# A change to a kernel

A Trainium2 kernel in Tile. Each change is traced through the code before it is run; then its result is given, and at the end why.

## The inputs

From the reference program:

~~~python
D_MODEL = 1024
BATCH = 1
SEQ = 1024
DEPTH = 1
HEAD_DIM = 64
Q_BLOCK = 128
EPS = 1e-6
NEG = -1e30
FORCE_SCORE = 1e4
SB_HEADS = 8
SB_W = SB_HEADS * HEAD_DIM
NSA_HEADS = 8
NSA_GROUPS = 2
NSA_HPG = NSA_HEADS // NSA_GROUPS
NSA_W = NSA_HEADS * HEAD_DIM
NSA_KV_W = NSA_GROUPS * HEAD_DIM
CMP_LEN = 32
CMP_STRIDE = 16
SEL_BLOCK = 64
SEL_TOPN = 4
WINDOW = 256
HGRN_HEADS = 4
HGRN_DK = 128
HGRN_DV = 128
HGRN_K_W = HGRN_HEADS * HGRN_DK
HGRN_V_W = HGRN_HEADS * HGRN_DV
HGRN_CHUNK = 64
N_BRANCH = 3
IN_SPLITS = (SB_W, SB_W, SB_W, NSA_W, 6 * NSA_KV_W, 3 * NSA_HEADS, HGRN_K_W, HGRN_K_W, HGRN_V_W, HGRN_V_W, N_BRANCH * D_MODEL)
IN_WIDTH = sum(IN_SPLITS)
PEER_HEADS = 8
PEER_NKEYS = 128
PEER_EXPERTS = PEER_NKEYS * PEER_NKEYS
PEER_TOPK = 16
PEER_QDIM = 128
PEER_TOK_CHUNK = 128
kernel_name = "hybrid_sb_nsa_hgrn2_peer"
_drawn_inputs = setup_inputs
def setup_inputs(seed: int = 0) -> dict:
    key = jax.random.key(seed)
    ks = jax.random.split(key, 20)
    f32 = jnp.float32
    nrm = lambda k, shape, s: jax.random.normal(k, shape, dtype=f32) * s
    L, D = DEPTH, D_MODEL
    return {
        "x": nrm(ks[0], (BATCH, SEQ, D), 1.0),
        "norm_mix": 1.0 + nrm(ks[1], (L, D), 0.02),
        "norm_ffn": 1.0 + nrm(ks[2], (L, D), 0.02),
        "w_in": nrm(ks[3], (L, D, IN_WIDTH), D ** -0.5),
        "nsa_w_cmp_k": nrm(ks[4], (L, CMP_LEN * HEAD_DIM, HEAD_DIM), (CMP_LEN * HEAD_DIM) ** -0.5),
        "nsa_w_cmp_v": nrm(ks[5], (L, CMP_LEN * HEAD_DIM, HEAD_DIM), (CMP_LEN * HEAD_DIM) ** -0.5),
        "nsa_cmp_pe": nrm(ks[6], (L, CMP_LEN, HEAD_DIM), 0.1),
        "hgrn_norm": 1.0 + nrm(ks[7], (L, HGRN_V_W), 0.02),
        "hgrn_lower_bounds": nrm(ks[8], (L, HGRN_K_W), 0.1),
        "w_branch_sb": nrm(ks[9], (L, SB_W, D), SB_W ** -0.5),
        "w_branch_nsa": nrm(ks[10], (L, NSA_W, D), NSA_W ** -0.5),
        "w_branch_hgrn": nrm(ks[11], (L, HGRN_V_W, D), HGRN_V_W ** -0.5),
        "w_out": nrm(ks[12], (L, D, D), 0.5 * D ** -0.5),
        "peer_w_q": nrm(ks[13], (L, D, PEER_HEADS * PEER_QDIM), D ** -0.5),
        "peer_sub_keys": nrm(ks[14], (L, 2, PEER_NKEYS, PEER_QDIM // 2), (PEER_QDIM // 2) ** -0.5),
        "peer_u": nrm(ks[15], (L, PEER_EXPERTS, D), D ** -0.5),
        "peer_v": nrm(ks[16], (L, PEER_EXPERTS, D), (PEER_HEADS * PEER_TOPK) ** -0.5),
        "norm_final": 1.0 + nrm(ks[17], (D,), 0.02),
    }
def setup_inputs(seed=0):
    import zlib
    import numpy as np
    out = dict(_drawn_inputs(seed))
    spreads = {}
    factors = {'norm_mix': 6.514,
     'norm_ffn': 64.0,
     'nsa_cmp_pe': 32.329,
     'hgrn_norm': 22.961,
     'norm_final': 8.267}
    for name, (base, spread) in spreads.items():
        noise = np.random.default_rng([zlib.crc32(name.encode()), seed]).standard_normal(out[name].shape)
        drawn = base * np.exp(spread * noise) if base else spread * noise
        out[name] = jnp.asarray(drawn.astype(out[name].dtype))
    for name, factor in factors.items():
        out[name] = (out[name] * factor).astype(out[name].dtype)
    return out
~~~

## The kernel

This version passes the check below. Parts that the changes do not touch are left out, as marked.

~~~python
# ... lines 1 to 3 stand in the diff
import numpy as np
import concourse.bacc as bacc
import concourse.bass as bass
import concourse.tile as tile
from concourse import mybir
from concourse._compat import with_exitstack
F32 = mybir.dt.float32
F16 = mybir.dt.float16
BF16 = mybir.dt.bfloat16
I32 = mybir.dt.int32
U32 = mybir.dt.uint32
U8 = mybir.dt.uint8
AF = mybir.ActivationFunctionType
ALU = mybir.AluOpType
AX = mybir.AxisListType
# ... lines 19 to 24 stand in the diff
T = 1024
D = 1024
TH = 512
NEGB = -(2.0 ** 100)
LOG_EXP = "natural_log_exp_and_others"
SW, SH, SH2, SM_ = 2.0 ** 9, 2.0 ** 6, 2.0 ** 3, 2.0 ** 3
SO = (2.0 ** 5, 2.0 ** 4, 2.0)
PS = 1.0 / (SW * SH)
EPS = 1e-6
SGT, SA = 2.0 ** 10, 2.0 ** 4
NEXP = 16384
TOPK = 16
SLOPES = [2.0 ** -(h + 1) for h in range(8)]
B_SBQ, B_SBK, B_SBV, B_NQ, B_NKV, B_NG = 0, 4, 8, 12, 16, 22
B_HQ, B_HF, B_HI, B_HG, B_MG, B_WO, B_PQ = 23, 27, 31, 35, 39, 63, 71
NBLK = 79
class Part:
    def __init__(self, i, t0, n):
        self.i, self.t0, self.n = i, t0, n
        self.nt, self.ti0 = n // 128, t0 // 128
        self.first, self.last = t0 == 0, t0 + n == T
# ... lines 46 to 50 left out
class Pool:
    caps, held, given, made, slots, labels, low = {}, {}, {}, {}, {}, {}, set()
    def __init__(self, pool, name, bufs):
        self.pool, self.name, self.bufs = pool, name, bufs
    def tile(self, shape, dt, tag=None, name=None, bufs=None):
        kw = {} if tag is None else {"tag": tag}
        if bufs is not None:
            kw["bufs"] = bufs
        key = self.name, tag
        made = Pool.made.setdefault(key, [])
        if key in Pool.slots:
            kw = {"tag": f"{tag}.{Pool.slots[key][len(made)]}", "bufs": 1}
        t = self.pool.tile(shape, dt, name=name, **kw)
        tag = t.tensor.tag if hasattr(t, "tensor") else t.tag
        Pool.caps[tag] = kw.get("bufs") or self.bufs
        Pool.held[tag] = self.name
        Pool.given[key] = tag
        made.append(t.tensor.name if hasattr(t, "tensor") else t.name)
        return t
EARLY, LATE = ("per", "w2", "ps_z", "ps_tr", "ps_ov"), ("late", "ps_a")
WIN = 2 ** 13 / 2.4
SEM = {"DVE": 24.0, "ACT": 23.0, "POOL": 259.0, "SP": 17.0, "PE": 46.0}
# ... lines 73 to 78 left out
ENGINES = {mybir.EngineType.PE: "PE", mybir.EngineType.DVE: "DVE", mybir.EngineType.Activation: "ACT", mybir.EngineType.Pool: "POOL", mybir.EngineType.SP: "SP"}
def free_mask(ap, sz, known={}):
    key = (sz, *(tuple(x) for x in ap))
    if key not in known:
        m = (1 << max(1, sz // 2)) - 1
        for s, c in reversed(ap):
            if s and c > 1:
                st, blk, n, res, pos = max(1, abs(s) * sz // 2), m, 1, 0, 0
                while c:
                    if c & 1:
                        res |= blk << (pos * st)
# ... lines 90 to 92 left out
                m = res
        known[key] = m
    return known[key]
class Op:
    def __init__(self, ins, k):
        self.ins, self.k, self.name, self.eng, self.kind = ins, k, ins.name, ENGINES[ins.engine], type(ins).__name__
        self.dma = self.kind == "InstDMACopy"
        self.func = getattr(ins, "func", None)
        self.outs = [self.access(x) for x in ins.outs if getattr(x, "bass_ap", None) is not None]
        self.reads = [self.access(x) for x in ins.ins if getattr(x, "bass_ap", None) is not None]
        self.done, self.order = set(), set()
        self.rank = float(k)
        self.cost()
    def access(self, x):
        b = x.bass_ap
        t, sz, ap = b.tensor, mybir.dt.size(x.dtype), [list(y) for y in x.ap]
        dram = bass.MemoryType.DRAM in str(getattr(t, "space", bass.MemoryType.DRAM))
# ... lines 110 to 114 left out
    def cost(self):
# ... lines 116 to 118 left out
        psum = any(bass.MemoryType.PSUM in str(getattr(a[0], "space", "")) for a in acc)
        half = all(a[2] == 2 for a in acc)
        i = self.ins
        if self.dma:
            self.busy, self.lag = {"SP": 440.0 if self.reads[0][2] == 4 else 372.0, "ACT": 384.0, "POOL": 1325.0}[self.eng], 0.0
            o, r = self.outs[0], self.reads[0]
            if self.eng == "POOL":
# ... lines 126 to 132 left out
        elif self.eng == "PE":
            wide = self.reads[-1][1][-1][1] if not self.outs else self.outs[0][1][0][1]
            if self.reads[0][2] == 4:
                self.busy = 109.0 * n / 128 if i.is_transpose else max(117.0 if wide <= 64 else 223.0, 1.682 * n)
                if i.is_transpose:
                    self.busy = 109.0 if n >= 128 else 83.0
            else:
                self.busy = max(117.0 if "float16" in str(i.ins[0].dtype) and "bf" not in str(i.ins[0].dtype) else 80.0, 0.4235 * n) if n <= 128 else 0.4235 * n
            self.lag = self.busy + 177
        elif self.eng == "ACT":
            if self.kind == "InstLoadActFuncSet":
                self.busy, self.lag = 1290.0, 1290.0
            else:
                self.busy = (52.0 if psum else 98.0) + ((180.0 if n < 1024 else 92.0) if len(self.outs) > 1 else 0.0) + 0.832 * n
                self.lag = self.busy + 115
        elif self.eng == "DVE":
            fast = not psum and (half or (self.kind in ("InstMemset", "InstTensorCopy", "InstTensorScalarPtr") and sum(1 for a in self.reads if math.prod([c for _, c in a[1][1:]]) > 1) <= 1))
            self.busy = 68 + (0.521 if fast else 1.042) * n
            if self.kind in ("InstMatchReplace", "InstMaxIndex"):
                self.busy += 52 if n >= 128 else 40
            elif self.kind == "InstTensorScalarPtr" and n == 1024 and len(self.outs) == 1 and self.outs[0][2] == 4:
                self.busy += 60
            elif getattr(i, "is_tensor_tensor_scan", False):
                self.busy = 60 + 2.083 * n
            elif self.kind == "InstTensorTensor" and n in (120, 128) and acc[0][1][0][1] == 64:
                self.busy = 365.0
            elif self.kind == "InstTensorReduce" and n == 320:
                self.busy = 613.0
            self.lag = self.busy + 92
        else:
            self.busy, self.lag = 32 + 0.83 * n, 106 + 0.83 * n
# ... lines 164 to 168 left out
            r *= c
        return r
def counted(instructions):
    return [i for i in instructions if type(i).__name__ not in ("BassTilePoolBoundary", "InstRegisterMove")]
def program(instructions, manual):
    ops = [Op(i, k) for k, i in enumerate(counted(instructions))]
    index = {o.name: o.k for o in ops}
    hist, users, first, last, seen = {}, {}, {}, {}, {}
    def hits(a, b):
        if a[0] == "G":
            return a[1] < b[2] and b[1] < a[2]
        return a[0] < b[1] and b[0] < a[1] and (a[2] & b[2]) != 0
    for o in ops:
        k, todo = o.k, []
        for a, w in [(a, True) for a in o.outs] + [(a, False) for a in o.reads]:
            t, ap, sz, dram, lo, p0, f0 = a
            if not hasattr(t, "tag"):
                continue
            if t.name.startswith("d_G"):
                c = lo // 128 % 32
                box = ("G", c, c + 1 if any(s == 128 * 32 * 128 and n > 1 for s, n in ap) else c + 16)
            else:
                box = (p0, p0 + ap[0][1], free_mask(ap[1:], sz) << (f0 * sz // 2))
            todo.append((t, box, w))
        for t, box, w in todo:
            for b, j, wj in hist.setdefault(t.name, []):
                if (w or wj) and j != k and hits(b, box):
                    p = ops[j]
                    if p.eng == o.eng and not p.dma and (o.eng == "PE" or (w and not wj)):
                        o.order.add(j)
                    else:
                        o.done.add(j)
        for t, box, w in todo:
            h = hist[t.name]
            if w and box[0] != "G":
                h[:] = [x for x in h if x[1] == k or not (x[0][0] >= box[0] and x[0][1] <= box[1] and x[0][2] & ~box[2] == 0)]
            h.append((box, k, w))
            u = users.setdefault(t.name, [])
            if not u or u[-1] != k:
                u.append(k)
            if t.name not in first:
                first[t.name] = (k, t.tag)
            elif first[t.name][0] != k:
                o.order.add(first[t.name][0])
        outs, ins = {t.name for t, _, w in todo if w}, {t.name for t, _, w in todo if not w}
        for nm in outs | ins:
            if (nm, o.eng) in last:
                o.order.add(last[nm, o.eng])
        for nm in outs:
            o.order.update(seen.pop((nm, o.eng), ()))
            last[nm, o.eng] = k
        for nm in ins - outs:
            seen.setdefault((nm, o.eng), []).append(k)
        o.order.discard(k)
        o.tiles = outs | ins
    lead, follows = {}, {}
    for a, b in manual:
        if a in index and b in index:
            o, p = ops[index[a]], ops[index[b]]
            o.order.add(p.k)
            if o.eng == p.eng == "ACT" and p.func in (AF.Sigmoid, AF.Gelu) and (o.kind == "InstLoadActFuncSet" or o.func == AF.Sigmoid):
# ... lines 230 to 232 left out
                group = {h} | {m for m, x in lead.items() if x == h}
                ops[h].done |= o.done - group
    for o in ops:
        o.order -= o.done
    queues = {}
    for nm, (k, tag) in first.items():
        if tag in Pool.caps and Pool.held[tag] != "drm":
            queues.setdefault(tag, []).append(nm)
    return ops, users, {nm: f[0] for nm, f in first.items()}, queues, follows
def list_schedule(prog):
    ops, users, first, queues, follows = prog
    n = len(ops)
    E = ("DVE", "ACT", "POOL", "SP", "PE")
    wait = [0] * n
    after_done, after_start, allocs = [[] for _ in ops], [[] for _ in ops], [[] for _ in ops]
    for o in ops:
        wait[o.k] += len(o.done) + len(o.order)
        for j in o.done:
            after_done[j].append(o.k)
        for j in o.order:
            after_start[j].append(o.k)
    early, late = set(), []
    for tag, q in queues.items():
        for j, nm in enumerate(q):
            allocs[first[nm]].append((tag, j))
            if Pool.held[tag] in EARLY:
                early.update(users[nm])
            elif Pool.held[tag] in LATE:
                late.append(first[nm])
    for k in late:
        wait[k] += 1
    left = {nm: len(u) for nm, u in users.items()}
    tag_of = {nm: tag for tag, q in queues.items() for nm in q}
    slots = {tag: [(0.0, s) for s in range(Pool.caps[tag])] for tag in queues}
    slot_of, parked = {}, {tag: {} for tag in queues}
    nxt = {tag: 0 for tag in queues}
    emptied, early_left, early_end = {}, [len(early)], [0.0]
    ready_at, begun, ended = [0.0] * n, [None] * n, [None] * n
    pend, avail = {e: [] for e in E}, {e: [] for e in E}
    free, idle, lock = {e: 0.0 for e in E}, {e: True for e in E}, {e: None for e in E}
    order = {e: [] for e in E}
    events, now, table = [], [0.0], [0]
    state, busy = [1.0], {}
    def pace(w):
        while len(state) <= w:
            b = busy.get(len(state) - 1, 0.0) / WIN
            state.append((0.5 if b < COLD else 1.0) if state[-1] == 1.0 else (1.0 if b >= WARM else 0.5))
        return state[w]
    def work_end(t, d):
        while True:
            w = int((t + 1e-6) // WIN)
            f, end = pace(w), (w + 1) * WIN
            if (end - t) * f >= d:
                return t + d / f
            d, t = d - (end - t) * f, end
    def count_busy(a, b):
        while a < b - 1e-9:
            w = int((a + 1e-6) // WIN)
            x = min(b, (w + 1) * WIN)
            busy[w] = busy.get(w, 0.0) + x - a
            a = max(x, a + 1e-3)
    flows, clock = {"POOL": [], "SP": [], "ACT": []}, [0.0]
    def flow_next():
        act = [q for q in flows.values() if q and q[0][2] <= clock[0] + 1e-6]
        na = min([q[0][2] for q in flows.values() if q and q[0][2] > clock[0] + 1e-6], default=1e18)
        return min(clock[0] + min(q[0][0] for q in act) * len(act), na) if act else na
    def flow_to(t):
        while True:
            act = [q for q in flows.values() if q and q[0][2] <= clock[0] + 1e-6]
            na = min([q[0][2] for q in flows.values() if q and q[0][2] > clock[0] + 1e-6], default=1e18)
            if not act:
                if na <= t:
                    clock[0] = na
                    continue
# ... lines 307 to 318 left out
    def full(e):
        return len(lanes[e]) >= LANES and ended[lanes[e][-LANES]] is None
    def less(k, t):
        wait[k] -= 1
        ready_at[k] = max(ready_at[k], t)
        if not wait[k]:
            e = ops[k].eng
            heapq.heappush(pend[e], (ready_at[k], ops[k].rank, k))
            if idle[e]:
                heapq.heappush(events, (max(now[0], free[e]), 1, E.index(e)))
    tags = list(queues)
    def place(tag, j, t, e):
        if j == nxt[tag]:
            for f, s in sorted(slots[tag], reverse=True):
                if f + (SEM[e] if f else 0.0) <= t + 1e-6:
                    return f, s
        return None
    def take(k, t):
        got = []
        for tag, j in allocs[k]:
            p = place(tag, j, t, ops[k].eng)
            if p is None:
                soon = [f + SEM[ops[k].eng] for f, _ in slots[tag] if f + SEM[ops[k].eng] > t + 1e-6]
# ... lines 342 to 344 left out
            got.append((tag, j, p))
        for tag, j, p in got:
            slots[tag].remove(p)
            slot_of[queues[tag][j]] = p[1]
# ... lines 349 to 351 left out
    def wake(tag, t):
        k = parked[tag].pop(nxt[tag], None)
        if k is not None:
            e = ops[k].eng
            heapq.heappush(avail[e], (ops[k].rank, k))
            if idle[e]:
                heapq.heappush(events, (max(t, free[e]), 1, E.index(e)))
    def finish(k, t):
        ended[k] = t
        if ops[k].dma:
            for e in ("SP", "ACT", "POOL"):
                if idle[e]:
                    heapq.heappush(events, (max(now[0], free[e]) + SEM[e], 1, E.index(e)))
        for j in after_done[k]:
            less(j, t + SEM[ops[j].eng])
        for nm in ops[k].tiles:
            left[nm] -= 1
            emptied[nm] = max(emptied.get(nm, 0.0), t)
            if not left[nm] and nm in tag_of:
                tag = tag_of[nm]
                slots[tag].append((emptied[nm], slot_of[nm]))
                heapq.heappush(events, (t + min(SEM.values()), 2, tags.index(tag)))
        if k in early:
            early_left[0] -= 1
            early_end[0] = max(early_end[0], t)
            if not early_left[0]:
                for j in late:
                    less(j, early_end[0] + SEM[ops[j].eng])
    def issue(e, k, t):
        o = ops[k]
        dur, lag = o.busy, o.lag
        if e == "ACT":
            if o.kind == "InstLoadActFuncSet":
                if table[0] == 0:
                    dur = lag = 0.0
                table[0] = 0
            elif TABLE.get(o.func, table[0]) != table[0]:
                t += 1290
                table[0] = TABLE[o.func]
        begun[k] = t
        order[e].append(k)
        if e == "PE":
            end = work_end(t, dur)
            count_busy(t, end)
            free[e] = end
            finish(k, work_end(t, lag))
        else:
            free[e] = t + dur
            if o.dma:
                flow_to(t)
                lanes[e].append(k)
                flows[e].append([o.work, k, t + LAND[e]])
# ... lines 404 to 408 left out
    def turn(e, t):
        if t < free[e] - 1e-9:
            idle[e] = False
            heapq.heappush(events, (free[e], 1, E.index(e)))
            return
        while pend[e] and pend[e][0][0] <= t + 1e-9:
# ... lines 415 to 417 left out
        if k is not None:
            if (ops[k].rank, k) not in avail[e]:
# ... lines 420 to 423 left out
            avail[e].remove((ops[k].rank, k))
            heapq.heapify(avail[e])
            tag = take(k, t)
            if tag is not None:
# ... lines 428 to 430 left out
        else:
            held = []
            while avail[e]:
                p, k = heapq.heappop(avail[e])
                soon = [x for x in pend[e] if x[1] < p and x[0] <= t + HOLD * ops[k].busy] if HOLD and e in HOLDS and pend[e] and pend[e][0][0] <= t + HOLD * ops[k].busy else []
                if ops[k].dma and full(e):
                    held.append((p, k))
                elif soon:
# ... lines 439 to 444 left out
                else:
                    tag = take(k, t)
                    if tag is None:
# ... lines 448 to 452 left out
        if k is None:
# ... lines 454 to 459 left out
        heapq.heappush(events, (free[e], 1, E.index(e)))
    for k in range(n):
        if not wait[k]:
            heapq.heappush(pend[ops[k].eng], (0.0, ops[k].rank, k))
    for e in E:
        heapq.heappush(events, (0.0, 1, E.index(e)))
    while True:
        te, td = events[0][0] if events else 1e18, flow_next()
        if min(te, td) > 1e17:
            break
        if td <= te:
            flow_to(td)
            continue
        t, what, x = heapq.heappop(events)
        now[0] = max(now[0], t)
        if what == 2:
            wake(tags[x], t)
        elif what:
            turn(E[x], t)
        else:
# ... lines 480 to 485 stand in the diff
    V, S, G, P = nc.vector, nc.scalar, nc.gpsimd, nc.tensor
    cst = Pool(ctx.enter_context(tc.tile_pool(name="cst", bufs=1)), "cst", 1)
    sm = Pool(ctx.enter_context(tc.tile_pool(name="sm", bufs=2)), "sm", 2)
    hpl = Pool(ctx.enter_context(tc.tile_pool(name="hpl", bufs=1)), "hpl", 1)
    gat = Pool(ctx.enter_context(tc.tile_pool(name="gat", bufs=1)), "gat", 1)
    drm = Pool(ctx.enter_context(tc.tile_pool(name="drm", bufs=1, space=bass.MemoryType.DRAM)), "drm", 1)
    htp = Pool(ctx.enter_context(tc.tile_pool(name="htp", bufs=2)), "htp", 2)
    wpl = Pool(ctx.enter_context(tc.tile_pool(name="wpl", bufs=2)), "wpl", 2)
    w4 = Pool(ctx.enter_context(tc.tile_pool(name="w4", bufs=4)), "w4", 4)
    wk = Pool(ctx.enter_context(tc.tile_pool(name="wk", bufs=1)), "wk", 1)
    ps_mm = Pool(ctx.enter_context(tc.tile_pool(name="ps_mm", bufs=2, space=PSUM)), "ps_mm", 2)
    mix = ExitStack()
    per = Pool(mix.enter_context(tc.tile_pool(name="per", bufs=1)), "per", 1)
    w2 = Pool(mix.enter_context(tc.tile_pool(name="w2", bufs=1)), "w2", 1)
    ps_z = Pool(mix.enter_context(tc.tile_pool(name="ps_z", bufs=ZB, space=PSUM)), "ps_z", ZB)
    ps_tr = Pool(mix.enter_context(tc.tile_pool(name="ps_tr", bufs=TB, space=PSUM)), "ps_tr", TB)
    ps_ov = mix.enter_context(tc.tile_pool(name="ps_ov", bufs=6 - ZB - TB, space=PSUM))
    mixing = [True]
    manual = []
    def keep(ins):
        i = ins.ins if hasattr(ins, "ins") else ins
        manual.append((i.name, next(j.name for j in reversed(nc.cur_bb.bb.instructions) if j is not i and j.engine == i.engine)))
    def log_exp():
        i = S.preload_act_table_set(LOG_EXP)
        if len(nc.cur_bb.bb.instructions) > 40:
            keep(i)
    def load(t, src):
        nc.sync.dma_start(t, src)
        return t
    def W4(name, shape=(128, 1024), dt=F32):
        return w4.tile(list(shape), dt, tag="w4", name=name)
    def W2(name, shape=(128, 512), dt=F32, tag="at", bufs=AT):
        return (wk if tag in ("at", "pre", "sg") else w2).tile(list(shape), dt, tag=tag, name=name, bufs=bufs)
    def PT(shape, name):
        if mixing[0]:
            return ps_tr.tile(list(shape), F32, tag="tr", name=name)
        return ps_mm.tile(list(shape), F32, tag="mm", name=name)
    def PRE(name, pt):
        return W2(name, (128, pt.n), tag="pre", bufs=3)
    def WT(name, pt, c, shape=(128, 1024), dt=F32):
        return wk.tile(list(shape), dt, tag=f"o{c}", name=name, bufs=1) if pt.last else W4(name, shape, dt)
    def SM(name, shape, dt=F32, bufs=None):
        return sm.tile(list(shape), dt, tag="sm" + name.split("_")[0], name=name, bufs=bufs)
# ... lines 529 to 605 left out
    def split(hi, lo, src, scale):
        S.activation(hi, src, AF.Copy, scale=scale)
        V.scalar_tensor_tensor(lo, in0=src, scalar=scale, in1=hi, op0=ALU.mult, op1=ALU.subtract)
# ... lines 609 to 626 left out
    def load_w(blk, name, pt, br=False):
        nk = 4 if br else 8
        w = wpl.tile([128, 2, nk, 128], F16, tag="wp", name=f"w_{name}", bufs=WB)
        key = (br, blk)
        if pt.first:
            raw = gat.tile([128, nk, 128], F32, tag="rows", name=f"wr_{name}", bufs=RB)
            nc.sync.dma_start(raw, (a["wbr"] if br else a["wblk"])[blk])
            split(w[:, 0], w[:, 1], raw, SW)
            d_w[key] = dram(f"dw{int(br)}_{blk}", (128, 2, nk, 128), F16)
            nc.sync.dma_start(d_w[key], w)
        else:
            nc.sync.dma_start(w, d_w[key])
# ... lines 639 to 663 left out
    def norm_rows(xt, gname, nm, ht=None):
        ht = W4(f"ht_{nm}") if ht is None else ht
# ... lines 666 to 685 left out
    class Piece:
        def __init__(self, fn, after=-10, before=1 << 30, deps=(), vector=False):
            self.fn, self.after, self.before, self.deps, self.done, self.vector = fn, after, before, list(deps), False, vector
            self.label = None
        def ready(self, t):
            return self.after <= t - 4 and all(d.done or d.ready(t) for d in self.deps)
        def emit(self, t):
            if not self.done:
                for d in self.deps:
                    d.emit(t)
                assert self.after <= t - 4
                self.done = True
                n = len(nc.cur_bb.bb.instructions)
                self.fn()
                if self.label:
                    for ins in nc.cur_bb.bb.instructions[n:]:
                        Pool.labels[ins.name] = self.label
    def norm_pieces(pt):
        nm = f"n{pt.i}"
# ... lines 705 to 720 left out
        if pt.first:
            return [both] + [lambda tl=tl, kk=kk: norm_cols(ht[tl], *hTs[pt.i], tl, kk, SH, f"{nm}_{tl}") for tl in range(pt.nt) for kk in range(2)]
        fns = []
        for tl in range(pt.nt):
            fns.append(lambda tl=tl: rows(tl))
            fns += [lambda tl=tl, kk=kk: norm_cols(ht[tl], *hTs[pt.i], tl, kk, SH, f"{nm}_{tl}") for kk in range(2)]
        return fns
    def sb_pieces(p, pt, st):
        nm = f"sb{p}_{pt.i}"
        o0, o1 = T - pt.t0 - pt.n, T - pt.t0
        def keep(t, d):
            if not pt.first:
                nc.sync.dma_start(t[:, o1:T], d[:, o1:T])
            if not pt.last:
# ... lines 735 to 754 left out
    def sb_items(p, pt, st):
        nm = f"sb{p}_{pt.i}"
        res = []
        def chunk(tl, hh, c0, c1, W):
# ... lines 759 to 786 left out
            def values():
                if tl == 0 and hh == 0 and c0 == 0:
                    st["ov"] = ps_ov.tile([128, 4, 128], F32, tag="ov", name=f"ov_{nm}")
                for c in range(0, n, 128):
                    vb = r0 + c0 + c
                    P.matmul(st["ov"][:, tl, b:b + 64], x["aT"][:, c:c + 128], st["v"][:, vb + b:vb + b + 64], start=(c0 + c == 0), stop=(c0 + c == W - 128))
            return [logits, weights, turned, values]
        for tl in range(pt.nt):
            W = 128 * (pt.ti0 + tl + 1)
            for hh in range(2):
                for c0 in range(0, W, 512):
                    res.append(chunk(tl, hh, c0, min(W, c0 + 512), W))
# ... lines 799 to 805 left out
        res.append([None, None, out, out2])
        return res
    def nsa_kv_pieces(pt, st):
        t0, n = pt.t0, pt.n
        nm = f"ns{pt.i}"
        np_ = n // 16
        c0, c1 = 0 if pt.first else t0 // 16 - 1, (t0 + n) // 16 - 1
# ... lines 813 to 828 left out
        def pieces(which):
# ... lines 830 to 840 left out
            if pt.first:
# ... lines 842 to 847 left out
            if not pt.last:
# ... lines 849 to 876 left out
    def nsa_items(g, tl, pt, st, kv):
        gn = f"ns{pt.i}g{g}"
        ti = pt.ti0 + tl
# ... lines 880 to 884 left out
        def c_logits():
            if tl == 0:
                st["og"] = W2(f"og_{gn}", (128, pt.nt, 256), tag="og", bufs=1)
            ct = load(SM(f"ct_{tn}", [128, 64], bufs=1), a["c_cmp"][ti])
# ... lines 889 to 902 left out
        def c_norm():
            s, zs = x["s"], x["zs"]
            V.reciprocal(zs, zs)
            if ti == 0:
                V.tensor_scalar(zs, zs, rowv, None, op0=ALU.mult)
            V.tensor_tensor(s, s, zs.unsqueeze(2).to_broadcast([128, 4, 64]), op=ALU.mult)
        def c_select():
            imp = SM(f"imp_{tn}", [128, 16])
            s1 = x["s1"]
            win = bass.AP(tensor=s1.tensor, offset=s1.offset, ap=[list(s1.ap[0]), [4, 16], [1, 5], [64, 4]])
            V.tensor_reduce(imp, win, axis=AX.XY, op=ALU.add)
            V.tensor_tensor(imp, imp, forced[:, ti, :], op=ALU.max)
# ... lines 915 to 921 left out
        def c_rows():
            tr = ps_tr.tile([128, 128], F32, tag="tr", name=f"trs_{tn}")
            P.transpose(tr[0:32, :], x["sel"], ident)
            V.scalar_tensor_tensor(qh[64:81, :, ts], in0=base[:, 0:128].unsqueeze(1).to_broadcast([17, 4, 128]), scalar=base[:, 128 + ti:129 + ti], in1=tr[0:17, :].unsqueeze(1).to_broadcast([17, 4, 128]), op0=ALU.add, op1=ALU.add)
# ... lines 926 to 931 left out
        def c_values():
            ovc = ps_ov.tile([128, 4, 64], F32, tag="ov", name=f"ovc_{tn}")
# ... lines 934 to 937 left out
        res = [[c_logits, c_norm, c_turn, c_values], [None, c_select, None, None], None, [None, None, None, c_rows]]
        sums = {}
        def head(br, i):
            lo = max(0, ti - 2) if br == 2 else 0
            W = (ti - lo + 1) * 128
# ... lines 943 to 948 left out
            def logits():
# ... lines 950 to 954 left out
                for c, (c0, c1) in enumerate(cs):
# ... lines 956 to 964 left out
                    else:
                        last = c1 == W
                        P.matmul(zv, qh[:, i, ts], ksel[0:81, g, c0:c1], start=True, stop=not last)
                        if last:
# ... lines 969 to 972 left out
                    y["e"].append(e)
# ... lines 974 to 978 left out
            def turned():
                y["eT"] = []
                for (c0, c1), e in zip(cs, y["e"]):
# ... lines 982 to 987 left out
                    y["eT"].append(eT)
            def values():
                if i == 0:
                    sums["ob"] = ps_ov.tile([128, 4, 64], F32, tag="ov", name=f"ob_{bn}")
                ob = sums["ob"]
                for (c0, c1), eT in zip(cs, y["eT"]):
                    for c in range(c0, c1, 128):
                        P.matmul(ob[:, i, :], eT[:, c - c0:c - c0 + 128], vt[:, (lo + c // 128) % vt.shape[1], g * 64:(g + 1) * 64], start=(c == 0), stop=(c == W - 128))
                if i < 3:
                    return
                zz = sums[br]
                rz = SM(f"rz_{bn}", [128, 4])
                if nz == 1:
                    V.reciprocal(rz, zz[:, :, 0])
                else:
                    V.tensor_reduce(rz, zz, axis=AX.X, op=ALU.add)
                    V.reciprocal(rz, rz)
                V.tensor_tensor(rz, rz, kv["gts"][:, tl, :].rearrange("p (h c) -> p h c", c=3)[:, 4 * g:4 * g + 4, br], op=ALU.mult)
                t = W2(f"ob_{bn}")[:, 0:256].rearrange("p (h d) -> p h d", h=4)
                V.tensor_tensor(t, ob, rz.unsqueeze(2).to_broadcast([128, 4, 64]), op=ALU.mult)
                V.tensor_tensor(oa(), oa(), t, op=ALU.add)
            return [logits, weights, turned, values]
        res[2] = head(2, 0)
        for br, i in ((2, 1), (2, 2), (2, 3), (1, 0), (1, 1), (1, 2), (1, 3)):
            res.append(head(br, i))
        if tl == pt.nt - 1:
# ... lines 1014 to 1019 left out
            res.append([None, None, None, lambda: (out(0), out(1))])
        return res
    def hg_pieces(h, pt, st):
        nm = f"hg{h}_{pt.i}"
# ... lines 1024 to 1038 left out
    def hg_items(h, pt, st):
        nm = f"hg{h}_{pt.i}"
# ... lines 1041 to 1072 left out
        def level(lv):
# ... lines 1074 to 1084 left out
            def products():
                raw = st["raw"]
                kq = bass.AP(tensor=raw.tensor, offset=raw.offset, ap=[list(raw.ap[0]), [2 * w, ns], [n + w, 2], [1, w]])
# ... lines 1088 to 1114 left out
        def state():
            b, q, iv = x["b"], st["raw"][:, 1], st["iv"]
            x["ov"] = ov = ps_ov.tile([128, TH], F32, tag="ov", name=f"ov_{nm}")[:, 0:n]
# ... lines 1118 to 1134 left out
            V.tensor_tensor(sq, sq, x["ov"], op=ALU.mult)
# ... lines 1136 to 1146 left out
    def sigmoids(hg, mg, ng):
# ... lines 1148 to 1152 left out
        if ng:
            work.append((ng["gts"], ng["gts"]))
        if mg:
            work.append((mg[0]["mg"], mg[0]["mg"]))
# ... lines 1157 to 1164 left out
    def tail_pieces(pt):
# ... lines 1166 to 1180 left out
        def wo(j):
            if j == 0:
                both = htp.tile([128, pt.nt, D], F32, tag="hT", name=f"x2_{pt.i}") if pt.last else None
                st["x2"] = [load(both[:, tl] if pt.last else W4(f"x2_{pt.i}_{tl}"), a["x"][pt.t0 + tl * 128:pt.t0 + (tl + 1) * 128, :]) for tl in range(pt.nt)]
# ... lines 1185 to 1207 left out
        rest.append(lambda: wo2(7))
# ... lines 1209 to 1211 left out
    def score_pieces(pt, st):
        def pq(h):
            if h == 0:
                both = WT(f"ts{pt.i}", pt, 2, (128, 2, pt.nt, 8, 2, 16))
                st["ts"], st["ti"] = both[:, 0], both[:, 1].bitcast(U32)
# ... lines 1217 to 1219 left out
        def pq2(h):
# ... lines 1221 to 1224 left out
            four = [(zs[:, tl, x * 128:x * 128 + 128], sv[:, tl, x * 128:x * 128 + 128], st["ts"][:, tl, h, x, :], st["ti"][:, tl, h, x, :]) for tl in range(pt.nt) for x in range(2)]
# ... lines 1226 to 1239 left out
    def route(pt, tile_no, ts_, ti_, gate):
        nm = f"rt{tile_no}"
        fa, fb, ua = W2(f"fa_{nm}"), W2(f"fb_{nm}"), W2(f"ua_{nm}", dt=U32)
        best = fa[:, 0:128].rearrange("p (h k) -> p h k", h=8)
# ... lines 1244 to 1249 left out
        for h0 in (0, 4):
# ... lines 1251 to 1255 left out
            four = [(cand[:, h - h0, :], best[:, h, :], pos[:, h, :]) for h in range(h0, h0 + 4)]
# ... lines 1257 to 1268 left out
        V.tensor_tensor(mb, best, best[:, :, 0:1].to_broadcast([128, 8, 16]), op=ALU.subtract)
# ... lines 1270 to 1306 left out
    def rows(name):
        return gat.tile([128, D], F32, tag="rows", name=name, bufs=RB)
    taken = [0, None]
    def late_rows(name):
        j = taken[0] % (RB + 6)
        taken[0] += 1
        j -= RB - 1
        if j < 0:
            return rows(name)
        if j >= 4:
            return wk.tile([128, D], F32, tag=f"o{j - 4}", name=name, bufs=1)
        if j % 2 == 0:
            taken[1] = htp.tile([128, 2, D], F32, tag="hT", name=f"rr_{name}")
        return taken[1][:, j % 2]
    ring = []
    turn_ = [0, 0]
    def ring_rows(name):
        if not ring:
            ring.append(per.tile([128, 2, D], F32, tag="stage", name="xrows"))
        j = turn_[0] % (RB + 1) - RB + 1
        turn_[0] += 1
        return rows(name) if j < 0 else ring[0][:, j]
    def branch_rows(name):
        j = turn_[1] % (RB + 2) - RB + 1
        turn_[1] += 1
        return rows(name) if j < 0 else wk.tile([128, D], F32, tag=f"o{j}", name=name, bufs=1)
# ... lines 1333 to 1339 stand in the diff
    load_ = {"DVE": 0.0, "PE": 0.0}
    def account():
        ins = nc.cur_bb.bb.instructions
        for i in ins[seen[0]:]:
            if i.engine == mybir.EngineType.DVE:
                load_["DVE"] += 0.06 + max([math.prod([x[1] for x in o.ap[1:]]) for o in [*i.outs, *i.ins] if len(getattr(o, "ap", ())) > 1] or [0]) / 960.0
            elif i.engine == mybir.EngineType.PE:
                load_["PE"] += math.prod([x[1] for x in i.outs[0].ap[1:]]) / 2400.0 * (4 if i.ins[0].dtype == F32 else 1)
        seen[0] = len(ins)
    gathered = []
    def gather_tile(ti):
        h2 = load(rows(f"gh2_{ti}"), d_h2[ti])
        idx = load(gat.tile([128, 128], I32, tag="gidx", name=f"gidx_{ti}", bufs=1), d_idx[ti])
        gate = load(gat.tile([128, 128], F32, tag="ggate", name=f"ggate_{ti}", bufs=2), d_gate[ti])
        hpre = gat.tile([128, 128], F32, tag="hpre", name=f"hpre_{ti}", bufs=1)
        G.memset(hpre, 0.0)
        act = gat.tile([128, 128], F32, tag="act", name=f"act_{ti}", bufs=1)
        for c in range(128):
            ur = home(ti, False, c)(f"u{ti}_{c}")
            G.indirect_dma_start(out=ur, out_offset=None, in_=a["peer_u"], in_offset=bass.IndirectOffsetOnAxis(ap=idx[:, c:c + 1], axis=0))
            gathered.append(V.scalar_tensor_tensor(ur, in0=ur, scalar=1.0, in1=h2, op0=ALU.mult, op1=ALU.mult, accum_out=hpre[:, c:c + 1]))
# ... lines 1361 to 1365 left out
        acc = load(rows(f"gacc_{ti}"), d_x2[ti])
        for c in range(128):
            vr = home(ti, True, c)(f"v{ti}_{c}")
            G.indirect_dma_start(out=vr, out_offset=None, in_=a["peer_v"], in_offset=bass.IndirectOffsetOnAxis(ap=idx[:, c:c + 1], axis=0))
            gathered.append(V.scalar_tensor_tensor(acc, in0=vr, scalar=act[:, c:c + 1], in1=acc, op0=ALU.mult, op1=ALU.add))
        with tc.high_priority():
            log_exp()
        y = rms_scale(acc, f"fin{ti}", rows(f"sqf{ti}"), "g")
        gf = load(rows(f"gf{ti}"), a["norm_final"].to_broadcast([128, D]))
        V.scalar_tensor_tensor(acc, in0=acc, scalar=y, in1=gf, op0=ALU.mult, op1=ALU.mult)
        nc.sync.dma_start(out[ti * 128:(ti + 1) * 128, :], acc)
    found = {}
    ROUTE_STEPS = 11
    def routes(pt, tl, tsa, tia):
        ti = pt.ti0 + tl
        gate = SM(f"gate_{ti}", [128, 8, 16], bufs=2)
        af, bf = yield from route(pt, ti, tsa[:, tl], tia[:, tl], gate)
        gate = gate.rearrange("p h k -> p (h k)")
        if pt not in DENSE:
            idx = SM(f"idx_{ti}", [128, 128], I32, bufs=1)
            V.scalar_tensor_tensor(af, in0=af, scalar=128.0, in1=bf, op0=ALU.mult, op1=ALU.add)
            V.tensor_copy(idx, af)
            nc.sync.dma_start(d_idx[ti], idx)
            nc.sync.dma_start(d_gate[ti], gate)
            return
        found[ti] = (af, bf, gate)
    def keep_route(ti):
        tr = ps_tr.tile([128, 3, 128], F32, tag="tr", name=f"trr_{ti}")
        for i, t in enumerate(found[ti]):
            P.transpose(tr[:, i, :], t, ident)
        i, c = ti // 2, ti % 2 * 128
# ... lines 1397 to 1403 left out
    NI = 128
# ... lines 1405 to 1425 left out
    items, start, end = [], {}, {}
    state = {}
    def put(key, its):
        start[key] = len(items)
        items.extend(its)
        end[key] = len(items) - 1
# ... lines 1432 to 1442 left out
    def chain(fns, after=-100, before=1 << 30, deps=(), vector=False, to=None):
        res = []
        for fn in fns:
            p = Piece(fn, after, before, list(deps) + res[-1:], vector)
            res.append(p)
        (pieces if to is None else to).extend(res)
        return res
    def at(pt, r, kind, table, other=-10):
        i = pt.i * 4 + r
        return table.get((i // 4, i % 4, kind), other)
    N = len(items)
    later = gather_tile(1)
    norms, gates, rests, routed = {}, {}, {}, {}
    for pt in PARTS:
# ... lines 1457 to 1459 left out
        kv = chain(nsa_kv_pieces(pt, state[i, "kv"]), at(pt, -1, "ns", end), start[i, 0, "ns"], here)
        for r in range(4):
            hg, ns, sb = (state[i, r, k] for k in ("hg", "ns", "sb"))
            if r in (0, 2):
                chain(nsa_q_pieces(r // 2, pt, ns), at(pt, r - 1, "ns", end), start[i, r, "ns"], here)
            sbp = sb_pieces(r, pt, sb)
            chain(sbp[1:2], at(pt, r - 2, "sb", end), start[i, r, "sb"], here)
            chain(sbp[0:1] + sbp[2:], at(pt, r - 1, "sb", end), start[i, r, "sb"], here)
            ripe = lambda d: max(d, start[i, 2, "hg"] + 4) if r == 3 and i > 1 else d
            p = chain(hg_pieces(r, pt, hg), ripe(at(pt, r - 2, "hg", end)), start[i, r, "hg"], here)
# ... lines 1470 to 1473 left out
            elif i:
# ... lines 1475 to 1478 left out
            if ng is not None:
# ... lines 1480 to 1484 left out
        gates["p", i] = chain(gate_pieces(3, pt, gates[i]), at(pt, 3, "hg", start), N if pt.last else start[i + 1, 0, "hg"], here)
        if pt.last:
# ... lines 1487 to 1491 left out
    def place_tail(pt):
# ... lines 1493 to 1496 left out
        dl = lambda j: 1 << 30 if pt.last else start[(nxt,) + DL[j]]
        to = ending if pt.last else None
        m = chain(merges, N - 1 if pt.last else start[nxt, 0, "hg"] - 1, dl(0), gates["s", i], to=to)
# ... lines 1500 to 1506 left out
        def step(tl):
            if ("rt", tl) not in st:
                st["rt", tl] = routes(pt, tl, st["ts"], st["ti"])
# ... lines 1510 to 1526 left out
    todo = sorted(pieces, key=lambda p: p.before)
# ... lines 1528 to 1530 left out
    while t < N + 3 or todo:
# ... lines 1532 to 1535 left out
        todo = [p for p in todo if not p.done]
        if t == 0:
            later_constants()
        for s_, k in ((c, t - c) for c in (0, 1, 3, 2)):
            if 0 <= k < N and items[k][s_]:
                items[k][s_]()
        account()
        stepped[0] = t
        for e, rate in (("DVE", RDVE), ("PE", RPE if t < N else REND)):
# ... lines 1545 to 1550 left out
            if e == "PE" and t >= N + 3:
                left = sum(p.vector for p in todo if not p.done)
# ... lines 1553 to 1556 left out
            while load_[e] < due[e]:
                p = next((p for p in todo if not p.done and p.vector == (e == "DVE") and all(d.done for d in p.deps) and p.ready(t + 1)), None) if t < N or not n else None
                if p is None:
# ... lines 1560 to 1563 left out
        todo = [p for p in todo if not p.done]
        if routed[0].done and not ring:
# ... lines 1566 to 1569 left out
            Pool.low.update(i.name for i in nc.cur_bb.bb.instructions[n:])
# ... lines 1571 to 1577 left out
    def gemm1(i):
# ... lines 1579 to 1581 left out
        u = wpl.tile([128, 2, 8, 128], F16, tag="wp", name=f"us{i}", bufs=WB)
# ... lines 1583 to 1587 left out
    order = list(range(NI))
    ges = {}
    for k in range(LEAD):
        ges[order[k]] = gemm1(order[k])
    mix.close()
    late = Pool(ctx.enter_context(tc.tile_pool(name="late", bufs=1)), "late", 1)
    ps_a = Pool(ctx.enter_context(tc.tile_pool(name="ps_a", bufs=1, space=PSUM)), "ps_a", 1)
    accs = [ps_a.tile([128, 512], F32, name=f"acc{i}") for i in range(6)]
    acc7 = late.tile([128, 2, 512], F32, name="acc7")
# ... lines 1597 to 1602 left out
    for k, i in enumerate(order):
        if k + LEAD < NI:
            ges[order[k + LEAD]] = gemm1(order[k + LEAD])
        raw = load(late.tile([128, D], F32, tag="vraw", name=f"vraw{i}", bufs=2), a["peer_v"][i * 128:(i + 1) * 128, :])
        v = late.tile([128, 2, D], F16, tag="v", name=f"vs{i}", bufs=6)
        split(v[:, 0], v[:, 1], raw, SW)
        if i // 8 not in gts:
            gts[i // 8] = []
            for c in (0, 16):
                gt = late.tile([128, 16, 8, 16], F32, tag="gt", name=f"gt{i}_{c}", bufs=3)
                nc.sync.dma_start(gt, d_G[i // 8, :, c:c + 16])
                gts[i // 8].append(gt)
# ... lines 1615 to 1618 left out
        ac = late.tile([128, 2, TH], F16, tag="ac", name=f"ac{i}", bufs=5)
        split(ac[:, 0], ac[:, 1], ge, 1.0)
        group.append((ac, v))
# ... lines 1622 to 1636 left out
        if k + LEAD >= NI:
            ys.append(load(W4(f"yd{len(ys)}"), d_x2[DENSE[0].ti0 + len(ys)]))
            if k == NI - 1:
                ys.append(load(W4("yd3"), d_x2[DENSE[0].ti0 + 3]))
                gfd = load(late.tile([128, D], F32, tag="v", name="gfd", bufs=6), a["norm_final"].to_broadcast([128, D]))
        while ending and gone < (k + 1) * TP:
# ... lines 1643 to 1646 left out
    for t in range(4):
# ... lines 1648 to 1650 left out
            V.scalar_tensor_tensor(yv, in0=(accs[t * 2 + dh] if t < 3 else acc7[:, dh]), scalar=1.0 / (SW * SA), in1=yv, op0=ALU.mult, op1=ALU.add)
        r = rms_scale(y, f"find{t}", late.tile([128, D], F32, tag="vraw", name=f"sqd{t}", bufs=2))
        V.scalar_tensor_tensor(y, in0=y, scalar=r, in1=gfd, op0=ALU.mult, op1=ALU.mult)
        nc.sync.dma_start(out[TD + t * 128:TD + (t + 1) * 128, :], y)
    for pt in PARTS:
        if pt not in DENSE:
            for tl in range(pt.nt):
                if pt.ti0 + tl:
                    for _ in later if pt.ti0 + tl == 1 else gather_tile(pt.ti0 + tl):
                        pass
    if not plan:
        prog = program(nc.cur_bb.bb.instructions, manual)
        ops = prog[0]
        index = {o.name: o.k for o in ops}
        d0, d1 = index[dense_from], index[dense_to]
        for o in ops:
            if o.name in Pool.low:
                o.rank += len(ops)
# ... lines 1669 to 1675 stand in the diff
    for ks in plan["order"].values():
        for j, k in zip(ks, ks[1:]):
            tc.add_manual_dep(ops[k], ops[j].name, mybir.DependencyInfo(mybir.DependencyClass.NoSync, mybir.DependencyReason.DATA), reason="order")
def trunk(tc: tile.TileContext, a: dict, out: bass.AP):
    nc = bacc.Bacc("TRN2", target_bir_lowering=False, num_devices=1)
    dry = {n: nc.dram_tensor(f"in_{n}_dram", [c for c in x.tensor.shape], x.tensor.dtype, kind="ExternalInput").ap() for n, x in a.items()}
    plan = {}
    Pool.slots = {}
    Pool.labels.clear()
    Pool.low = set()
    Pool.made.clear()
    try:
        with tile.TileContext(nc, schedule_with_timeline_sim=True) as t:
            work(t, dry, nc.dram_tensor("out_0_dram", [c for c in out.tensor.shape], F32, kind="ExternalOutput").ap(), plan)
    except Traced:
        pass
    Pool.slots = {key: [plan["slots"].get(nm, 0) for nm in made] for key, made in Pool.made.items() if key[1] is not None and Pool.held[Pool.given[key]] != "drm" and Pool.caps[Pool.given[key]] > 1}
    Pool.made.clear()
    work(tc, a, out, plan)
def _constants():
# ... lines 1696 to 1700 left out
    for l in range(7):
        late = ((np.arange(128) >> l) & 1) == 1
        lv[:, l, :] = (((s >> (l + 1)) == (t >> (l + 1))) & (((s >> l) & 1) == 0))[:, late]
# ... lines 1704 to 1731 left out
def _layout(inp):
# ... lines 1733 to 1735 left out
    for o, n in ((0, 512), (512, 512), (1024, 512), (1536, 512), (2048, 768), (2816, 24), (2840, 512), (3352, 512), (3864, 512), (4376, 512), (4888, 3072)):
# ... lines 1737 to 1739 left out
        cols.append(x)
# ... lines 1741 to 1763 left out
def kernel(**inputs):
    import concourse.bacc as _bacc
    from concourse.bass_utils import run_bass_kernel_spmd as _run
    nc = _bacc.Bacc("TRN2", target_bir_lowering=False, num_devices=1)
    arrays, args = {}, {}
    for name, v in {**_layout(inputs), **_constants()}.items():
# ... lines 1770 to 1776 left out
~~~

## The check

Each version is built for the chip and then run in the instruction-level simulator with its race detector on. The run must end, and the outputs must be finite and agree with the reference within bounds. A version can fail by a data race, a semaphore race, a deadlock, NaN or inf, wrong values, a read of memory that it has not written, or a refusal by the build. The simulator fills memory that was never written with NaN and refuses most reads of bytes that still belong to an earlier tile. Tile gives a tile its slot at its first write; tiles of one tag take their slots in the order in which the code first writes them, while other ready work may be reordered; a deadlock over slots is found when the kernel is built.

## Change 1, to the kernel above

~~~diff
--- before.py
+++ after.py
@@ -1,3 +1,4 @@
+import bisect
 import heapq
 import math
 from contextlib import ExitStack
@@ -19,6 +20,7 @@
 PSUM = bass.MemoryType.PSUM
 RPE, RDVE, REND, PD = 3.5, 3.0, 5.0, 1.2
 ROW0 = 500
+PASSES = 12
 TP, LEAD = 3, 3
 EVERY = 2
 RB, WB, AT, ZB, TB = 5, 4, 8, 2, 3
@@ -480,6 +482,40 @@
             finish(x, t)
     assert all(b is not None for b in begun), "the order does not close"
     return order, begun, ended, slot_of
+def late_ranks(prog, res):
+    ops, users, first, queues, _ = prog
+    order, begun, ended, slot_of = res
+    end = max(ended)
+    after, dur = [[] for _ in ops], [0.0] * len(ops)
+    for o in ops:
+        for j in o.done:
+            after[j].append((o.k, ended[j] - begun[j] + SEM[o.eng]))
+        for j in o.order:
+            after[j].append((o.k, 0.0))
+    for tag, q in queues.items():
+        last = {}
+        for nm in sorted(q, key=lambda nm: begun[first[nm]]):
+            s, f = slot_of[nm], first[nm]
+            for u in users[last[s]] if s in last else ():
+                after[u].append((f, min(ended[u] - begun[u] + SEM[ops[f].eng], max(0.0, begun[f] - begun[u]))))
+            last[s] = nm
+    for ks in order.values():
+        for j, k in zip(ks, ks[1:] + [None]):
+            dur[j] = ops[j].busy if k is None else min(ops[j].busy, begun[k] - begun[j])
+    gaps, late = {e: [(0.0, end + 1e5)] for e in order}, [0.0] * len(ops)
+    for i in sorted(range(len(ops)), key=lambda i: (-begun[i], -i)):
+        hi = min([end - ended[i] + begun[i]] + [late[j] - g for j, g in after[i]])
+        free, d = gaps[ops[i].eng], dur[i]
+        p = bisect.bisect_right(free, (hi, 1e18)) - 1
+        while p >= 0 and min(hi, free[p][1] - d) < free[p][0] - 1e-9:
+            p -= 1
+        if p < 0:
+            late[i] = begun[i]
+            continue
+        a, b = free[p]
+        late[i] = x = min(hi, b - d)
+        free[p:p + 1] = [(u, v) for u, v in ((a, x), (x + d, b)) if v - u > 1.0]
+    return late
 @with_exitstack
 def work(ctx: ExitStack, tc: tile.TileContext, a: dict, out: bass.AP, plan: dict):
     nc = tc.nc
@@ -1333,7 +1369,7 @@
     def home(ti, second, c):
         if ti // 2 == PARTS[-1].i:
             return late_rows
-        if ti == 0 or not second and c < 128:
+        if ti == 0 or not second and c < 96:
             return ring_rows
         return branch_rows if second and c >= 999 else rows
     seen = [0]
@@ -1669,7 +1705,13 @@
         for r, i in enumerate(gathered):
             if r >= ROW0:
                 ops[index[i.ins.name if hasattr(i, "ins") else i.name]].rank = d0 + (d1 - d0) * (r - ROW0) / (len(gathered) - ROW0)
-        res = list_schedule(prog)
+        res = best = list_schedule(prog)
+        for _ in range(PASSES):
+            for o, r in zip(ops, late_ranks(prog, res)):
+                o.rank = r
+            res = list_schedule(prog)
+            best = min(best, res, key=lambda r: max(r[2]))
+        res = best
         plan["order"], plan["slots"] = res[0], res[3]
         raise Traced
     ops = counted(nc.cur_bb.bb.instructions)
~~~

### Trace

1. Hunks, in order.
   - `import bisect` at the top.
   - `PASSES = 12`, a module constant.
   - A new Python function `late_ranks(prog, res)`. It emits no instruction and touches `ops`, `users`, `first`, `queues` and one schedule result.
   - In `home`, `c < 128` becomes `c < 96`. This moves some gathered rows between the tile `xrows` (pool `per`, tag `stage`) and tag `rows` (pool `gat`, `bufs=RB` = 5).
   - In the dry half of `work`, one call of `list_schedule` becomes 13 calls with new ranks, and the shortest result supplies `plan["order"]` and `plan["slots"]`.

2. Names. `bisect.bisect_right` is covered by the import. `SEM`, `ops`, `index` and `prog` exist at their uses. Each `res` is the 4-tuple returned by `return order, begun, ended, slot_of`, and `max(r[2])` takes the largest `ended`. The unpacking of `prog` into five matches `return ops, users, {...}, queues, follows`. Closed.

3. `home`. The loops are `for c in range(128)` in each half. Before, a first-half row with `ti != 0` outside the last part always went to `ring_rows`. Now c = 0 to 95 go to `ring_rows`, while c = 96 to 127 fall to `return branch_rows if second and c >= 999 else rows`; `second` is False, so they take `rows`.
   - `ring_rows`: `turn_[0] % 6 - 4` gives -4, -3, -2, -1, 0, 1. Four turns take `rows`, two take `ring[0][:, 0]` and `[:, 1]`, both inside [128, 2, D].
   - For c = 96 the tile is `rows("u1_96")`, a fresh [128, 1024] F32 tile of the same tag and shape. The indirect DMA writes it in full before the `scalar_tensor_tensor` reads it.

4. Can `rows` run out of slots with more tiles in it? While the first half of `gather_tile(1)` runs, `h2` holds one `rows` slot. That leaves four of five. Each `ur` is read by the one vector instruction after its DMA and then freed. Program order therefore needs two slots, plus those of an interleaved `load_w` raw tile, which `split` and nothing later reads, or a row of a generator that is suspended. The passing code had the same holders with four of every six rows already there. Closed.

5. Is `xrows` used after `mix.close()` in a new place? The hunk only removes accesses: 32 gathers of `gather_tile(1)` no longer go through the ring, which removes about a third of those as `xrows` users. `ti` = 0 keeps the ring throughout. The early set in `list_schedule` can only shrink. No fresh overlap with pool `late`.

6. `late_ranks`, data flow. An edge goes from j to o for every `done` and `order`. Operations are visited by falling `begun`, then falling index, so successors have their value when `late[j] - g` is read. A tie that runs the other way reads the initial 0.0, which yields a poor rank but no exception. With `hi` below 0, `bisect_right` over gaps that start at 0.0 gives p = -1, and `late[i] = begun[i]` is taken. If the gap list is empty, p is also -1. `dur` of the last entry takes the `k is None` arm. For slots, `slot_of[nm]` exists for every queued tile once the assertion in `list_schedule` has held. The function returns a list of floats, and `zip(ops, late_ranks(prog, res))` evaluates it before the first `o.rank` is changed.

7. Are ranks ever more than priorities? `heapq.heappush(pend[e], (ready_at[k], ops[k].rank, k))` and the `avail` heap use them to choose among ready operations. `wait[k]` is still built from `len(o.done) + len(o.order)`, so no dependence can be skipped. The lowered ranks of `Pool.low` and the `ROW0` ranks are overwritten after the first pass, which alters time only.

8. Can a changed priority jam the list scheduler on slots, so that `assert all(b is not None for b in begun)` fires? `place` grants tile j only when `j == nxt[tag]`, and `queues` is filled in program order of first use. Take the earliest unissued operation k in program order. All its predecessors are earlier, hence finished. For its tag, only tiles first written before k can hold slots, since later ones wait for `nxt`. Every such tile that is dead at k in program order has been freed. So k finds a slot whenever program order itself fits, under any ranks. Late operations add `early_left`; early users come before the late pool in the trace, subject to step 5. The assertion should hold. The lines that handle `HOLD`, `follows` and a refused `take` are left out; the printed code gives no rank-dependent loss there.

9. Is state carried from pass to pass? `slots`, `left`, `wait`, `order`, `flows`, `clock`, `state`, `busy`, `table`, `parked` are created inside `list_schedule`. `flows[e].append([o.work, k, ...])` copies a number into a fresh list. `ops` keeps only `rank` as the altered field. Whether the left-out lines pop from `follows` cannot be read.

10. Pairing of order and slots. `res = best` precedes `plan["order"], plan["slots"] = res[0], res[3]`, so both come from the same pass. `best` starts as the first result, thus the final result is one complete closed schedule. `Pool.slots` maps names in `made` order to `tag.slot` with `bufs` 1; the second `work` traces the same rows because `home`, `ring` and the turn counters do not read the plan. Names and indices agree between the two traces.

11. Could the new engine orders contradict dependences the framework tracks more coarsely than `program` does? `add_manual_dep` chains each engine's list with NoSync edges, and true edges still receive semaphores, so an under-modelled dependence would end as a cycle found at the build, not as a race. Candidates are the `d_G` box, which is reduced to column ranges, and PSUM tiles such as `ov` with several writers. Same-tile operations of which one writes keep engine order through `last` and `seen`, and disjoint slices of one bank could still be reordered between engines. The tests for exact boxes rest on left-out lines in `access`. The Trainium skill's PSUM page forbids two engines on one bank and quadrant at once; a framework edge for that would serialize the pair. No printed chain closes a cycle through it.

12. ACT order. Table-changing instructions keep their `manual` edges in `o.order`, and `late_ranks` treats them as ordinary edges. Numerical results do not depend on which ready operation goes first, and accumulation chains on PE over one tile stay in order by `last`. The skill's ScalarE page warns that a missing table gives garbage silently, but says that the compiler back end puts a load before each activation that needs one.

13. Weighing. The row move is sound, the rank function is arithmetic only, and slot safety follows from the in-order queues. The riskiest new access is the rows c = 96 to 127 in tag `rows`, closed by the DMA that fills each tile before its single reader. The residual danger is a build-time deadlock from a reordered schedule and an edge missing from the model. A pass is forecast.

Verdict before the run: it passes the check (chance of passing: 84 in 100).

### Result

The version deadlocked.

~~~text
DeadlockException: Deadlock detected!
Tile w_mg0_6_1_10800 (needed by I-10801, InstDMACopy from kernel.py::674) is waiting for a slot of tag 'wp.0' of pool 'wpl' (bufs=1); all of that tag's slots are held by w_r2_hg0_2_10406.
Tile sel_ns2g0t0_12300 (needed by I-12301, InstMemset from kernel.py::956) is waiting for a slot of tag 'smsel.1' of pool 'sm' (bufs=1); all of that tag's slots are held by sel_ns1g1t0_10296.
Tile ob_ns1g1t0b2h0_10451 (needed by I-10452, InstMatmult from kernel.py::1031) is waiting for a slot of tag 'ov' of pool 'ps_ov' (bufs=1); all of that tag's slots are held by ovc_ns1g1t0_10402.
If the tiles on a line above must be live at the same time, raise bufs= for their tag or give some of them another tag.
  line 1815, in kernel: with tile.TileContext(nc, schedule_with_timeline_sim=True) as tc:
~~~

## Trying a fix

The third line of the message shows the fault. `ob_ns1g1t0b2h0_10451` needs the one `ov` slot, held by `ovc_ns1g1t0_10402`. `ps_ov` is the only printed pool not wrapped in `Pool`, so its tag never enters `Pool.caps`, and `program` builds no queue for it. `list_schedule` may put I-10452 on PE ahead of work that the last reader of `ovc` needs. Near-program ranks hid this; the line `o.rank = r` lets that reader drift late. Likely I-12301 waits for the PE transpose of `sel_ns1g1t0_10296`, queued behind I-10452; the readers of `w_r2_hg0_2_10406`, for which I-10801 waits, likely stand there too. The repair tried here gives the scheduler and `late_ranks` the `ov` slot edge; wrapping the pool does both.

~~~diff
--- before.py
+++ after.py
@@ -536,5 +536,5 @@
     ps_z = Pool(mix.enter_context(tc.tile_pool(name="ps_z", bufs=ZB, space=PSUM)), "ps_z", ZB)
     ps_tr = Pool(mix.enter_context(tc.tile_pool(name="ps_tr", bufs=TB, space=PSUM)), "ps_tr", TB)
-    ps_ov = mix.enter_context(tc.tile_pool(name="ps_ov", bufs=6 - ZB - TB, space=PSUM))
+    ps_ov = Pool(mix.enter_context(tc.tile_pool(name="ps_ov", bufs=6 - ZB - TB, space=PSUM)), "ps_ov", 6 - ZB - TB)
     mixing = [True]
     manual = []
~~~

With the wrapper, `ov` has a capacity of 1 and a queue, so `place` holds the first write of each `ov` tile until every user of the one before has ended. The engine orders then agree with the real slot. A capacity of 1 leaves the tag name alone, and `EARLY` already lists `ps_ov`. The space does not change. Risks are an `ov` call in a left-out line, a jam in the list scheduler, or another edge that the model lacks; a pass is likelier. Chance of passing: 86 in 100.

The patched version passed the check.

The run confirms that giving `ps_ov` a queue in the planner is enough for the check, with all of change 1 kept, `c < 96` included. The patched version was not run on a chip. It does not show which operation closed the cycle; the PE transpose and the readers of `w_r2_hg0_2` were guesses. The patch cures the fault for the check. Because `EARLY` lists "ps_ov", the wrapper also puts the users of the `ov` tiles into `early`, so that the planner holds the first writes of the late pools until they have ended; the run does not separate this edge from the slot queue, but the message names the `ov` slot.

## Why change 1 failed

A slot limit that Tile enforces must also be a constraint of the planner, because `add_manual_dep` fixes the planner's order on every engine. The number of `ov` slots is `bufs=6 - ZB - TB`, which is 6 - 2 - 3 = 1, and `program` queues a tag only `if tag in Pool.caps`. Before the change, one schedule ranked mostly by program index, `float(k)`, kept an order that happened to respect that slot.

On a chip. The build stops while the instructions are being ordered, so no program exists and nothing reaches a chip.

The trace in hindsight. Step 8 went wrong. It argued that "k finds a slot whenever program order itself fits, under any ranks" and applied this to every tag, without checking that every tag is in `queues`. `EARLY` lists "ps_ov", a name that `Pool.held` never received in the failing version, so the `ov` tiles did not put their users into `early` either. The assertion "the order does not close" can therefore hold in the planner while Tile deadlocks.

Step 10's "complete closed schedule" is true only inside that model. Step 7 shares the error: ranks alter only time when every constraint is modelled.

Step 11 came near. It named `ov`, coarser tracking and a cycle at the build, but it looked at accesses to one bank and not at the slot. Its remark that a framework edge "would serialize the pair" is no comfort, since an extra wait against a fixed engine order can close a cycle. The patched version passed with the boxes for PSUM left as they were, so that doubt was not the fault here.

Step 13 repeats the error of step 8 with "slot safety follows from the in-order queues", although it rightly names a build-time deadlock from an edge missing in the model as the residual danger. The `home` analysis in steps 3 and 4 agrees with the last run, which kept `c < 96`.

To carry over. When a change gives a planner new priorities and its order is imposed on Tile, check that every limited tag, and each further dependence Tile adds, is in the planner's model. An order that closes in the model proves nothing about a pool the model skips.
